# A change to a kernel

A Trainium2 kernel in raw Bass. Each change is traced through the code before it is run; then its result is given, and at the end why.

## The inputs

From the reference program:

~~~python
D_MODEL = 1024
BATCH = 1
SEQ = 256
DEPTH = 2
DEC_BATCH = 8
DEC_SEQ = 1
PAST_LEN = 1024
PAGE_SIZE = 128
BRANCH_W = D_MODEL // 2
HEAD_DIM = 64
ROPE_THETA = 500000.0
EPS = 1e-6
NEG = -1e30
FORCE = 1e9
Q_BLOCK = 128
HG_HEADS = 4
HG_K = BRANCH_W // HG_HEADS
HG_V = BRANCH_W // HG_HEADS
HG_CHUNK = 64
DSA_HEADS = BRANCH_W // HEAD_DIM
DSA_KV_HEADS = 2
IDX_HEADS = 8
IDX_DIM = 64
DSA_TOPK = 256
NSA_HEADS = BRANCH_W // HEAD_DIM
NSA_KV_HEADS = 2
CMP_BLOCK = 32
CMP_STRIDE = 16
CMP_HIDDEN = HEAD_DIM
SEL_BLOCK = 64
SEL_TOPN = 16
WINDOW = 512
DSA_KV_W = DSA_KV_HEADS * HEAD_DIM
NSA_KV_W = NSA_KV_HEADS * HEAD_DIM
IN_SPLITS = (
    HG_HEADS * HG_K, HG_HEADS * HG_K, HG_HEADS * HG_V, BRANCH_W,
    DSA_HEADS * HEAD_DIM, DSA_KV_W, DSA_KV_W, IDX_HEADS * IDX_DIM, IDX_DIM, IDX_HEADS, BRANCH_W,
    NSA_HEADS * HEAD_DIM, NSA_KV_W, NSA_KV_W, NSA_KV_W, NSA_KV_W, NSA_KV_W, NSA_KV_W, NSA_HEADS * 3, BRANCH_W,
    D_MODEL, D_MODEL, D_MODEL,
)
def setup_inputs(seed: int = 0) -> dict:
    key = jax.random.key(seed)
    ks = jax.random.split(key, 20)
    nrm = lambda k, shape, scale: scale * jax.random.normal(k, shape, jnp.float32)
    n_pages = PAST_LEN // PAGE_SIZE
    n_used = DEC_BATCH * n_pages
    n_phys = n_used + (n_used + 3) // 4
    page_table = jax.random.permutation(ks[2], n_phys)[:n_used].reshape(DEC_BATCH, n_pages).astype(jnp.int32)
    wc = min(WINDOW, PAST_LEN)
    return {
        'x_prompt': nrm(ks[0], (BATCH, SEQ, D_MODEL), 1.0),
        'x_sample': nrm(ks[1], (DEC_BATCH, DEC_SEQ, D_MODEL), 1.0),
        'cache_kv': nrm(ks[3], (DEPTH, n_phys, PAGE_SIZE, CACHE_W), 1.0),
        'page_table': page_table,
        'state_win': nrm(ks[4], (DEPTH, DEC_BATCH, wc, WIN_W), 1.0),
        'state_hgrn': nrm(ks[5], (DEPTH, DEC_BATCH, HG_HEADS, HG_K, HG_V), 0.3),
        'norm_g': 1.0 + nrm(ks[6], (DEPTH, D_MODEL), 0.02),
        'w_in': nrm(ks[7], (DEPTH, D_MODEL, IN_COLS), D_MODEL ** -0.5),
        'hgrn_lb_logits': nrm(ks[8], (DEPTH, HG_HEADS * HG_K), 0.5),
        'hgrn_onorm_g': 1.0 + nrm(ks[9], (DEPTH, HG_HEADS * HG_V), 0.02),
        'dsa_qk_norm_g': 1.0 + nrm(ks[10], (DEPTH, 2, HEAD_DIM), 0.02),
        'dsa_idx_k_norm_g': 1.0 + nrm(ks[11], (DEPTH, IDX_DIM), 0.02),
        'nsa_qk_norm_g': 1.0 + nrm(ks[12], (DEPTH, 4, HEAD_DIM), 0.02),
        'nsa_cmp_pe': nrm(ks[13], (DEPTH, 2, CMP_BLOCK, HEAD_DIM), 0.1),
        'nsa_cmp_w1': nrm(ks[14], (DEPTH, 2, CMP_BLOCK * HEAD_DIM, CMP_HIDDEN), (CMP_BLOCK * HEAD_DIM) ** -0.5),
        'nsa_cmp_b1': nrm(ks[15], (DEPTH, 2, CMP_HIDDEN), 0.01),
        'nsa_cmp_w2': nrm(ks[16], (DEPTH, 2, CMP_HIDDEN, HEAD_DIM), CMP_HIDDEN ** -0.5),
        'w_branch': nrm(ks[17], (DEPTH, 3, BRANCH_W, D_MODEL), BRANCH_W ** -0.5),
        'w_out': nrm(ks[18], (DEPTH, D_MODEL, D_MODEL), D_MODEL ** -0.5),
    }
def setup_inputs(seed=0):
    import zlib
    import numpy as np
    out = dict(_drawn_inputs(seed))
    spreads = {}
    factors = {'hgrn_onorm_g': 5.776,
     'dsa_qk_norm_g': 7.088,
     'dsa_idx_k_norm_g': 6.094,
     'nsa_qk_norm_g': 4.405,
     'nsa_cmp_pe': 5.228,
     'nsa_cmp_b1': 43.758}
    for name, (base, spread) in spreads.items():
        noise = np.random.default_rng([zlib.crc32(name.encode()), seed]).standard_normal(out[name].shape)
        drawn = base * np.exp(spread * noise) if base else spread * noise
        out[name] = jnp.asarray(drawn.astype(out[name].dtype))
    for name, factor in factors.items():
        out[name] = (out[name] * factor).astype(out[name].dtype)
    return out
~~~

## The kernel

This version passes the check below. Parts that the changes do not touch are left out, as marked.

~~~python
import numpy as np
import concourse.bass as bass
from concourse import mybir
from contextlib import ExitStack
F32 = mybir.dt.float32
I32 = mybir.dt.int32
ALU = mybir.AluOpType
ACT = mybir.ActivationFunctionType
AXX = mybir.AxisListType.X
D = 1024
LP = 256
NS = 8
LT = LP + NS
DEPTH = 2
PAST = 1024
PAGE = 128
NPG = PAST // PAGE
BW = D // 2
HD = 64
NH = 8
KD = D // 128
TOPK_P, TOPK_S = 64, 256
CB, CS = 32, 16
NCP = (LP - CB) // CS + 1
NCS = (PAST - CB) // CS + 1
SB = 64
NSEL = PAST // SB + 1
WIN = 512
CW = 832
NEG, FORCE, TAKEN = -1e30, 1e9, -3e38
EPS = 1e-6
SCALE = HD ** -0.5
ROWS = NS * NH
NU = 5
NW = NS * NU
ST = CS // 2
NBLK = PAST // CS
NPB = LP // CS
C_HQ, C_HF, C_HI, C_HG = 0, 512, 1024, 1536
C_DQ, C_DK, C_IQ, C_IK, C_DG = 2048, 2560, 2816, 3328, 3400
C_NQ, C_NCK, C_NSK, C_NWK, C_NBG, C_NG, C_MA = 3912, 4424, 4680, 4936, 5192, 5216, 5728
Z_IQ, Z_DQ, Z_NQ, Z_IK, Z_DK, Z_NCK, Z_NSK, Z_NWK, Z_NCV, Z_IW, Z_NBG, Z_DV, Z_NSV, Z_HQ = (
    0, 4, 8, 12, 13, 14, 15, 16, 17, 18, 19, 20, 21, 24)
NZ = 28
def _pair(name, col, z, g, kind="T"):
    segs = [(col + 128 * g, 128), (col + 256 + 128 * g, 128)]
    return (name, segs, [(kind, z + 2 * g, 0, 128), (kind, z + 2 * g + 1, 128, 128)])
SLABS = [
# ... lines 49 to 67 left out
PAIRS = ("iq", "dq", "nq", "g1", "g2")
GROUPS = {"iq": (Z_IQ, 4, False, None), "k": (Z_IK, 5, True, [2, 1, 4, 5, 6]),
          "dq": (Z_DQ, 4, True, [0] * 4), "nq": (Z_NQ, 4, True, [3] * 4)}
FRONT = ["iq0", "iq1", "ikw", "rot iq", "dkv", "n1", "n2", "n3", "dq0", "ss k", "dq1", "rot k", "nq0", "ss dq", "nq1", "rot dq"]
SQUARES = {GROUPS[n][0] + i: (b, i, n) for n, b in (("k", 0), ("dq", 1), ("nq", 0)) for i in range(GROUPS[n][1])}
BACK = ["hf0", "hf1", "hq0", "hq1", "hi0", "hi1"]
GATES = ["g00", "g01", "g10", "g11", "g20", "g21"]
GATE_JOBS = [(n, j) for n in GATES for j in range(2)]
GATE_SLABS = [(f"m{_a}{i}", "mix", _a, i) for _a in range(3) for i in range(4)]
GATE_SLABS += [(f"b{_a}{i}", "branch", _a, i) for _a in range(3) for i in range(2)]
NMIX = 3 * KD
OUT_SLABS = [(f"o{i}", "out", 0, i) for i in range(4)]
SLAB_OF = {s[0]: s for s in SLABS}
STREAM = ([n for n in FRONT + BACK + GATES if n in SLAB_OF] + [s[0] for s in GATE_SLABS] + [s[0] for s in OUT_SLABS])
NSLOT = 3
def slab_dmas(name):
    if name in SLAB_OF:
        return len(SLAB_OF[name][1]) * (2 if name[:2] in PAIRS else 1)
    if name[0] == "b":
        return 1 if name[1] == "0" else 2
    return 1
SLOT_AT, SLOT_USES, SLOT_DMAS = {}, [0] * NSLOT, [0] * NSLOT
# ... lines 90 to 94 left out
JOB_AT, LAST_JOB, NJOB = {}, {}, 0
# ... lines 96 to 102 left out
LAST_USE = {}
# ... lines 104 to 106 left out
LAST_IN_SLOT = {SLOT_AT[_n][0]: _n for _n in STREAM}
CONST = {}
# ... lines 109 to 115 left out
NCONST = _off
NFIRST = 4 * 128
# ... lines 118 to 163 left out
def branch_gate_rows():
    m = np.zeros((24, 3, 4, 128), np.float32)
    for h in range(NH):
        for c in range(3):
            m[h * 3 + c, c, h % 4, (h // 4) * HD:(h // 4 + 1) * HD] = 1
    return m.reshape(24, 12 * 128)
def hybrid_step(nc, x_prompt, x_sample, cache_kv, page_table, state_win, state_hgrn, norm_g, w_in,
# ... lines 171 to 174 left out
    with ctx:
        def sb(name, shape, dt=F32):
            return ctx.enter_context(nc.sbuf_tensor(name, shape, dt))
        def sem(name):
            return ctx.enter_context(nc.semaphore(name))
# ... lines 180 to 186 left out
        Y = sb("Y", [128, 3, 4, LT])
        QF = sb("QF", [128, 3, 64])
        QC = sb("QC", [128, 2, NS * (ROWS + NH)])
# ... lines 190 to 193 left out
        NQ = PAST // 4
# ... lines 195 to 217 left out
        ARENA = 30680
        arena = sb("arena", [128, ARENA])
        def at(off, *shape, rows=128):
            n = int(np.prod(shape))
            assert off + n <= ARENA, (off, shape)
            v = arena[0:rows, off:off + n]
            if len(shape) == 2:
                v = v.rearrange("p (a b) -> p a b", a=shape[0])
            if len(shape) == 3:
                v = v.rearrange("p (a b c) -> p a b c", a=shape[0], b=shape[1])
            if len(shape) == 4:
                v = v.rearrange("p (a b c d) -> p a b c d", a=shape[0], b=shape[1], c=shape[2])
            return v
        Z = at(0, NZ, LT)
# ... lines 232 to 234 left out
        VD = at(18208, NS, 128)
        HSQ = at(26528, 4 * LT)
        HO = at(25472, 4, LT)
        HV = at(10656, 3, BW)
        RL = at(12192, 2, 384)
        acc = at(12960, 384)
        msk = at(13728, 384)
        QI = at(13344, 4 * 80)
        iwS = at(13664, NS)
        ikst = at(14112, 2, NPG, 2 * HD)
        RI = at(14112, PAST // 2)
# ... lines 246 to 249 left out
        SQ = (at(18208, 5, LT), at(22168, 4, LT))
        T1 = at(19528, 5, LT)
        T2 = at(20848, 5, LT)
        S = at(14112, NS, 4, 128)
        E_ = at(18208, 4, LP)
        D_ = at(19232, 4, LP)
        M_ = at(20256, 2, 1024)
# ... lines 257 to 259 left out
        AT = at(25472, 3, 4, 128)
        SX = (at(18208, 2, 512), at(19232, 2, 1024))
        PT = (at(21280, 2, 512), at(16128, 2, 1024))
        OC = at(22816, 3, 4, LP)
        SC = at(25888, 2, NH, NCP)
        XP = at(12192, 2, ST, 2 * NPB + 2)
# ... lines 266 to 270 left out
        PTC = at(10656, NH, LP)
        nbs = at(14112, LT)
        gsel = at(14376, 12, 128)
        V = at(0, NS, NPG, 2, 128)
        cT = at(8192, 2, 2, ST, 4 * NBLK)
        Vw = at(16384, NS, 4, 128)
        kst = at(18432, 4, 2, 512)
        kws = at(22528, 2, 4, 128)
        KT = at(23552, 2, 512)
# ... lines 280 to 283 left out
        CV = at(26592, NS, 128)
# ... lines 285 to 291 left out
        SS = at(20480, PAST + 8)
        SW = at(21512, WIN + 8)
# ... lines 294 to 301 left out
        spill = nc.dram_tensor("spill", [2, 128, KD * LT], F32, kind="Internal").ap()
        xr = at(24000, 2, D)
        xsr = at(26048, D)[0:NS]
        SQX = at(18208, KD, LT)
        rstd = at(23500, LT)
        def K(name, rows=128):
            o, w = CONST[name]
            return cst[0:rows, o:o + w]
# ... lines 310 to 312 left out
        ps = ctx.enter_context(nc.psum_tensor("ps", [128, 8, 512], F32))
        all_steps = []
        class Steps:
            def __init__(self, name, steps, lead=0):
                self.sem, self.steps, self.done, self.lead = sem(name), list(steps), 0, lead
                self.n = len(self.steps)
                all_steps.append(self)
            def __call__(self, r, step):
                return r * self.n + (self.steps.index(step) + 1 + self.lead * self.n)
            def before(self, r, step):
                assert self.lead
                return r * self.n + (self.steps.index(step) + 1)
            def mark(self, step):
                assert self.steps[self.done % len(self.steps)] == step, (step, self.steps, self.done)
                self.done += 1
                return 1
# ... lines 329 to 362 left out
        LV = list(range(9))
# ... lines 364 to 367 left out
        GH = [(t, g) for t in range(2) for g in range(2)]
# ... lines 369 to 385 left out
        GR = list(range(NS // 2))
# ... lines 387 to 399 left out
        HEADS = (0, 4, 1, 5, 2, 6, 3, 7)
# ... lines 401 to 405 left out
        def values(a, t):
            return (row[:, t, 128:256], row[:, t, 704:832], wrow[:, t, 128:256])[a]
        def slab_view(name):
            slot = SLOT_AT[name][0]
            k = 4 if name[0] == "b" else KD
            return slab[:, slot, :].rearrange("p (k c) -> p k c", k=k)
# ... lines 412 to 438 left out
        def blocks_of(s, k, u):
            return cT[halves[u], s // 2 % 2, :, :, :].rearrange("p v t (g b n) -> p v g b n t", g=2, b=2)[:, :, :, s % 2, 16 * k:16 * k + 16, :]
        def pairs_of(bank, g, u):
            return ps[halves[g], bank, :].rearrange("p (v n t u) -> p v n t u", v=2, t=ST, u=2)[:, :, :, :, u]
        def key_and_selected(pg, c):
            return bass.AP(pg.tensor, pg[:, c:c + 128].offset, [pg.ap[0], [576, 2], [1, 128]], runtime_checks=pg.runtime_checks)
        def page_numbers(engine, odd):
            return {(s, i): engine.value_load(pt[0:1, s * NPG + i:s * NPG + i + 1], min_val=0, max_val=cache_kv.shape[1] - 1)
                    for s in range(NS) for i in range(odd, NPG, 2)}
        def page_rows(l, page):
            return cache_kv[bass.ds(l, 1), bass.ds(page, 1), :, :].rearrange("a b p c -> p (a b) c")[:, 0]
        def load_index_keys(engine, l, pair, pages):
            u = pair % 2
            engine.wait_ge(skey_p.sem, skey_p(l, f"T {pair - 2}") if pair >= 2 else skey_p.before(l, f"T {pair + 2}"))
            for i in range(NPG):
                for h in range(2):
                    if (2 * pair + h, i) in pages:
                        engine.dma_start(ikst[:, u, i, h * HD:h * HD + HD], page_rows(l, pages[2 * pair + h, i])[:, 256:320])\
                            .then_inc(ik_in[u][i % 2], 16)
        def load_keys(engine, l, s, odd, pages):
            for k in range(4):
                u = s * 4 + k
                pg = page_rows(l, pages[s, 2 * k + odd])
                if s:
                    engine.wait_ge(pg_p.sem, pg_p(l, f"T {(s - 1) * NU + k}"))
                engine.dma_start(kst[:, u % 4, odd, 0:128], pg[:, 0:128]).then_inc(page_in[u % 4][odd], 16)
                engine.dma_start(kst[:, u % 4, odd, 128:512], pg[:, 320:704]).then_inc(page_in[u % 4][odd], 16)
        def load_values(engine, l, s, odd, pages):
            for k in range(4):
                pg = page_rows(l, pages[s, 2 * k + odd])
                engine.dma_start(V[:, s, 2 * k + odd, :, :], key_and_selected(pg, 128)).then_inc(v_in[odd], 16)
        def first_keys(engine, l, odd, pages):
            engine.wait_ge(at_p.sem, at_p(l, "o 21"))
            load_keys(engine, l, 0, odd, pages)
            load_values(engine, l, 0, odd, pages)
        def window_values(engine, l, s):
            sw = state_win[l, s].rearrange("(t p) c -> p t c", t=4)
            engine.dma_start(Vw[:, s, :, :], sw[:, :, 128:256]).then_inc(v_in[1], 16)
# ... lines 477 to 482 left out
            def small_loads(l):
                l1 = bass.ds(l, 1)
                sp.dma_start(norm_row, norm_g[l1, :].rearrange("a (k p) -> (a k) p", k=KD)).then_inc(small_in, 16)
                sp.dma_start(gho[:, :], hgrn_onorm_g[l1, :].rearrange("a (h v) -> v (a h)", h=4)).then_inc(small_in, 16)
                sp.dma_start(gains_row[0:2, :], dsa_qk_norm_g[l1].rearrange("a g d -> (a g) d")).then_inc(small_in, 16)
                sp.dma_start(gains_row[2:3, :], dsa_idx_k_norm_g[l1]).then_inc(small_in, 16)
                sp.dma_start(gains_row[3:7, :], nsa_qk_norm_g[l1].rearrange("a g d -> (a g) d")).then_inc(small_in, 16)
                sp.dma_start(pe_row, nsa_cmp_pe[l1].rearrange("a k s d -> s (a k) d")).then_inc(small_in, 16)
                sp.dma_start(b1[0:HD, :], nsa_cmp_b1[l1].rearrange("a k d -> d (a k)")).then_inc(small_in, 16)
                for i, (kv, c) in enumerate(((0, 0), (0, HD), (1, 0))):
                    sp.dma_start(w2[:, i, c:c + HD], nsa_cmp_w2[l, kv]).then_inc(small_in, 16)
# ... lines 494 to 649 left out
        def is_T(job):
            return job[0] not in "VS"
        @block.tensor
        def _(pe):
# ... lines 654 to 656 left out
            def small_transposes(l):
                pe.wait_ge(small_in, l * 160 + 160)
                nc.tensor.transpose(ps[:, 7, 0:71], small_row[0:71, :], ident[0:71, 0:71]).then_inc(norm_p.sem, norm_p.mark("small"))
            def sum_squares(l, k):
                pe.wait_ge(norm_a.sem, norm_a(l, f"sq {k}"))
                last = mm(ps[:, 6, 0:LT], ones, SQX[:, k, :], start=(k == 0), stop=(k == KD - 1))
                if k == KD - 1:
                    last.then_inc(norm_p.sem, norm_p.mark("sum"))
# ... lines 665 to 675 left out
            for l in range(DEPTH):
# ... lines 677 to 764 left out
                def dots(n):
                    if n >= 2:
                        pe.wait_ge(pidx_a.sem, pidx_a(l, f"relu {n - 2}"))
                    h = HEADS[n]
                    r, j, bank = halves[h // 4], h % 4, 4 + n % 2
                    mm(ps[:, bank, 0:128], Z[r, Z_IQ + j, 0:128], Z[r, Z_IK, 0:128], start=True, stop=True)
                    mm(ps[:, bank, 128:384], Z[r, Z_IQ + j, 128:256], Z[r, Z_IK, 0:256], start=True, stop=True)\
                        .then_inc(pidx_p.sem, pidx_p.mark(f"dot {n}"))
                def key_transposes(pair):
                    u = pair % 2
                    for i in range(2):
                        pe.wait_ge(ik_in[u][i], (l * 2 + pair // 2 + 1) * NPG * 16)
                    if pair >= 2:
                        pe.wait_ge(skey_a.sem, skey_a(l, f"T {pair - 2}"))
                    for i in range(NPG):
                        last = nc.tensor.transpose(ps[:, 2 + 2 * u + i // 4, (i % 4) * 128:(i % 4) * 128 + 128], ikst[:, u, i, :], ident)
                    last.then_inc(skey_p.sem, skey_p.mark(f"T {pair}"))
                def key_scores(pair):
                    pe.wait_ge(skey_a.sem, skey_a(l, f"T {pair}"))
                    for i, h2 in enumerate(halves):
                        last = mm(ps[h2, 6, :], QI[:, pair * ROWS:(pair + 1) * ROWS], ikT[:, pair % 2, i * 512:i * 512 + 512],
                                  start=(pair == 0), stop=(pair == 3))
                    last.then_inc(skey_p.sem, skey_p.mark(f"dot {pair}"))
# ... lines 788 to 819 left out
                def arrived(name):
                    slot, use, dmas = SLOT_AT[name]
                    pe.wait_ge(slab_in[slot], (l * SLOT_DMAS[slot] + dmas) * 16)
                    return slab_view(name)
                def mix(bank, after=None):
                    n = next(mixes)
                    if after is not None:
                        pe.wait_ge(mx_a.sem, mx_a(l, f"m {after}"))
                    a, d = n // KD, n % KD
                    v = arrived(f"m{a}{d // 2}")
                    for k in range(KD):
                        last = mm(ps[:, bank, 0:LT], v[:, k, (d % 2) * 128:(d % 2) * 128 + 128], hT[:, k, :], start=(k == 0), stop=(k == KD - 1))
                    last.then_inc(mx_p.sem, mx_p.mark(f"m {n}"))
                def mixed(n):
                    pe.wait_ge(mx_a.sem, mx_a(l, f"m {n}"))
# ... lines 835 to 898 left out
                def outer(i):
                    for h in range(4):
                        last = mm(ps[:, (2, 3, 6, 7)[h], :], HK[eight[h], :], VD[eight[h], 4 * i:4 * i + 4, :], start=True, stop=True)
                    last.then_inc(hg_p.sem, hg_p.mark(f"kv {i}"))
# ... lines 903 to 913 left out
                def scores(a, t):
                    _, zq, zk = attn[a]
                    for j in range(4):
                        for g, r in enumerate(halves):
                            q = Z[r, zq + j, t * 128:t * 128 + 128]
                            if t == 0:
                                last = mm(ps[:, g, j * 128:j * 128 + 128], q, Z[r, zk, 0:128], start=True, stop=True)
                            else:
                                last = mm(ps[:, 2 + 2 * g + j // 2, (j % 2) * 256:(j % 2) * 256 + 256], q, Z[r, zk, 0:256], start=True, stop=True)
                    last.then_inc(at_p.sem, at_p.mark(f"s {a}{t}"))
# ... lines 924 to 1012 left out
                def page_scores(w):
                    s, j = w // NU, w % NU
                    pe.wait_ge(pg_a.sem, pg_a(l, f"K {w}"))
                    first, end = s == 0, s == NS - 1
                    if j < 4:
                        for a, h in enumerate(halves):
                            last = mm(ps[h, j // 2, (j % 2) * 256:(j % 2) * 256 + 256], QC[:, a, s * ROWS:(s + 1) * ROWS],
                                      KT[:, w % 2, a * 256:(a + 1) * 256], start=first and j % 2 == 0, stop=end and j % 2 == 1)
                    else:
                        for i, h in enumerate(halves):
                            last = mm(ps[h, 2, 0:256], QC[:, 1, s * ROWS:(s + 1) * ROWS], KT[:, w % 2, i * 256:(i + 1) * 256], start=first, stop=end)
                    last.then_inc(pg_p.sem, pg_p.mark(f"s {w}"))
                def taken_from(w):
                    pe.wait_ge(pg_v.sem, pg_v(l, f"C {w}"))
                    pe.wait_ge(pg_a.sem, pg_a(l, f"C {w}"))
                def compress(g, part):
                    kv = part // 2
                    for t in range(4 * (part % 2), 4 * (part % 2) + 4):
                        last = mm(ps[:, 7, kv * 256:(kv + 1) * 256], w1[:, kv, t, :], cT[:, g % 2, kv, t, :], start=(t == 0), stop=(t == ST - 1))
                    if part == 3:
                        last.then_inc(dc_p.sem, dc_p.mark(f"h {g}"))
                def compressed(g):
                    pe.wait_ge(dc_a.sem, dc_a(l, f"hid {g}"))
                    for x in range(2):
                        mm(ps[:, 7, 0:2 * NCS], w2[:, x, :], hid[:, 0, x].rearrange("p b n -> p (b n)"), start=(x == 0), stop=(x == 1))
                    for b in range(2):
                        for x in range(2):
                            o = 128 + 128 * b + HD * x
                            last = mm(ps[0:NCS, 7, o:o + HD], hid[:, 1, x, b, :], w2[:, 2, 0:HD], start=True, stop=True)
                    last.then_inc(dc_p.sem, dc_p.mark(f"w {g}"))
                for w in range(NW):
# ... lines 1044 to 1048 left out
                    if j < 4:
# ... lines 1050 to 1053 left out
                        for bank, cols in ((kb, (0, 384)), (kb + 1, (128, 256))):
                            for a, c in enumerate(cols):
                                for i in range(2):
                                    o = a * 256 + i * 128
                                    last = nc.tensor.transpose(ps[:, bank, o:o + 128], kst[:, u % 4, i, c:c + 128], ident)
                    else:
                        pe.wait_ge(win_in[s % 2], (l * 4 + s // 2 + 1) * 16)
# ... lines 1061 to 1157 left out
                def rows_again(k):
                    pe.wait_ge(nx_v.sem, nx_v(l + 1, f"x {k}"))
                    c = slice((k % 4) * 128, (k % 4) * 128 + 128)
                    for t in range(2):
                        last = nc.tensor.transpose(ps[:, 4 + 2 * t + k // 4, c], xT[:, k, t * 128:t * 128 + 128], ident)
                    last.then_inc(y_p.sem, y_p.mark(f"y {k}"))
# ... lines 1164 to 1184 left out
        IW_SCALE = NH ** -0.5 * HD ** -0.5
        taken = float(np.float32(TAKEN))
        @block.scalar
        def _(act):
            A = nc.scalar.activation
            def copy(out, in_, scale=1.0):
                return A(out, in_, ACT.Copy, scale=scale)
            def silu_gates(a):
                y = Y[:, a].rearrange("p a j t -> p (a j t)")
                A(y, y, ACT.Silu)
            act.sem_inc(proj_free, 2)
            for l in range(DEPTH):
# ... lines 1197 to 1249 left out
                def roots(name):
                    n = GROUPS[name][1]
                    act.wait_ge(grp_p.sem, grp_p(l, f"ss {name}"))
                    A(T1[:, 0:n, :], ps[:, 2:2 + n, 0:LT], ACT.Ln, bias=epsb[:, :])
                    act.drain()
                    A(T1[:, 0:n, :], T1[:, 0:n, :], ACT.Exp, scale=-0.5).then_inc(grp_a.sem, grp_a.mark(f"rs {name}"))
# ... lines 1256 to 1279 left out
                def relus(n):
                    act.wait_ge(pidx_p.sem, pidx_p(l, f"dot {n}"))
                    if n >= 2:
                        act.wait_ge(pidx_v.sem, pidx_v(l, f"acc {n - 2}"))
                    A(RL[:, n % 2, :], ps[:, 4 + n % 2, 0:384], ACT.Relu).then_inc(pidx_a.sem, pidx_a.mark(f"relu {n}"))
                def take_keys(pair):
                    act.wait_ge(skey_p.sem, skey_p(l, f"T {pair}"))
                    if pair >= 2:
                        act.wait_ge(skey_p.sem, skey_p(l, f"dot {pair - 2}"))
                    copy(ikT[:, pair % 2, :].rearrange("p (b c) -> p b c", b=2), ps[:, 2 + 2 * (pair % 2):4 + 2 * (pair % 2), :])\
                        .then_inc(skey_a.sem, skey_a.mark(f"T {pair}"))
                relus(0)
                relus(1)
                take_keys(0)
                relus(2)
                relus(3)
                evacuate("hq1", 0)
                for n in range(4, NH):
                    relus(n)
                evacuate("hq1", 1)
                act.drain().then_inc(hg_a.sem, hg_a.mark("gates"))
                take_keys(1)
                take_keys(2)
                act.wait_ge(hg_v.sem, hg_v(l, "f"))
                A(D_, fT[:, :, 0:LP], ACT.Ln).then_inc(hg_a.sem, hg_a.mark("ln"))
                evacuate("hi0")
                take_keys(3)
                DE = (E_, D_)
                act.wait_ge(hg_v.sem, hg_v(l, "d 0"))
                A(E_, E_, ACT.Exp).then_inc(hg_a.sem, hg_a.mark("e 0"))
                evacuate("hi1", 0)
                act.wait_ge(skey_p.sem, skey_p(l, "dot 3"))
                A(RI, ps[:, 6, :], ACT.Relu).then_inc(sidx_a.sem, sidx_a.mark("relu"))
                evacuate("hi1", 1)
                gates = iter(GATE_JOBS)
                mixes = iter(range(NMIX))
                def take(bank, func=ACT.Copy):
                    n = next(mixes)
                    act.wait_ge(mx_p.sem, mx_p(l, f"m {n}"))
                    A(mix_at[n], ps[:, bank, 0:LT], func).then_inc(mx_a.sem, mx_a.mark(f"m {n}"))
                for i in range(1, 9):
                    act.wait_ge(hg_v.sem, hg_v(l, f"d {i}"))
                    A(DE[i % 2], DE[i % 2], ACT.Exp).then_inc(hg_a.sem, hg_a.mark(f"e {i}"))
                    evacuate(*next(gates))
                act.wait_ge(hg_p.sem, hg_p(l, "a 7"))
                copy(AT[:, 2, :, :], ps[:, 6, :].rearrange("p (h t) -> p h t", h=4)).then_inc(hg_a.sem, hg_a.mark("far"))
                evacuate(*next(gates))
                act.wait_ge(hg_p.sem, hg_p(l, "o"))
                for t in range(2):
                    last = copy(HO[:, :, t * 128:t * 128 + 128], ps[:, 6 + t, :].rearrange("p (h t) -> p h t", h=4))
                last.then_inc(hg_a.sem, hg_a.mark("o"))
                evacuate(*next(gates))
                act.wait_ge(hg_p.sem, hg_p(l, "kfT"))
                copy(M_[:, 1, :].rearrange("p (b c) -> p b c", b=2), ps[:, 2:4, :]).then_inc(hg_a.sem, hg_a.mark("kfT"))
                act.wait_ge(hg_p.sem, hg_p(l, "kd"))
                copy(HK[all4], ps[all4, 5, 0:128]).then_inc(hg_a.sem, hg_a.mark("kd"))
                evacuate(*next(gates))
                act.wait_ge(hg_p.sem, hg_p(l, "sfin"))
                copy(cb[:, :, 0:128], ps[:, 4, :].rearrange("p (h v) -> p h v", h=4)).then_inc(hg_a.sem, hg_a.mark("sfin"))
                evacuate(*next(gates))
                act.drain()
                silu_gates(slice(0, 2))
                act.wait_ge(hg_p.sem, hg_p(l, "od"))
                copy(od[all4], ps[all4, 5, 128:256]).then_inc(hg_a.sem, hg_a.mark("od"))
                act.wait_ge(hg_p.sem, hg_p(l, "odT"))
                copy(HO[:, :, seq_cols], ps[:, 4, 0:128].rearrange("p (h s) -> p h s", h=4)[:, :, 0:NS]).then_inc(hg_a.sem, hg_a.mark("odT"))
                act.drain()
                A(HSQ, HO.rearrange("p h t -> p (h t)"), ACT.Square).then_inc(hg_a.sem, hg_a.mark("sq"))
                take(0)
                act.wait_ge(hg_p.sem, hg_p(l, "ss"))
                hsq = HSQ.rearrange("p (i c) -> p i c", i=3)
                A(hsq[:, 0:2, :], ps[:, 4:6, 0:352], ACT.Ln, scale=1.0 / 128, bias=epsb[:, :])
                A(hsq[:, 2, :], ps[:, 1, 0:352], ACT.Ln, scale=1.0 / 128, bias=epsb[:, :]).then_inc(hg_a.sem, hg_a.mark("ln ss"))
                act.drain()
                A(HSQ, HSQ, ACT.Exp, scale=-0.5).then_inc(hg_a.sem, hg_a.mark("rs"))
                def exps(a):
                    for t, g in GH:
                        act.wait_ge(at_v.sem, at_v(l, f"s {a}{t}{g}"))
                        x = SX[t][:, g, :].rearrange("p (j s) -> p j s", j=4)
                        c = 8 * t + 4 * g
                        for j in range(4):
                            A(x[:, j, :], x[:, j, :], ACT.Exp, bias=st[:, c + j:c + j + 1], accum_out=sa[:, c + j:c + j + 1])
                        act.drain().then_inc(at_a.sem, at_a.mark(f"e {a}{t}{g}"))
                        if a == 0 and (t, g) != (0, 0):
                            take((6, 7, 6)[2 * t + g - 1])
                        if a and t:
                            take((6, 0)[g])
                exps(0)
                for a in range(3):
                    for t, g in GH:
                        act.wait_ge(at_p.sem, at_p(l, f"t {a}{t}{g}"))
                        if a:
                            act.wait_ge(at_p.sem, at_p(l, f"o {a - 1}{t}"))
                        elif t:
                            act.wait_ge(hs_out, l * 16 + 16)
                        else:
                            act.wait_ge(hg_out, l * 16 + 16)
                        b, n = ((g, 1), (2 + 2 * g, 2))[t]
                        copy(PT[t][:, g, :].rearrange("p (b c) -> p b c", b=n), ps[:, b:b + n, :]).then_inc(at_a.sem, at_a.mark(f"pt {a}{t}{g}"))
                    if a < 2:
                        exps(a + 1)
                for kv in range(2):
                    act.wait_ge(cp_p.sem, cp_p(l, f"h {kv}"))
                    copy(hB[:, kv, :], ps[HD:128, kv, 0:2 * NPB + 2]).then_inc(cp_a.sem, cp_a.mark(f"hb {kv}"))
                silu_gates(slice(2, 3))
                for kv in range(2):
                    act.wait_ge(cp_v.sem, cp_v(l, f"sum {kv}"))
                    A(hidP[:, kv, :], hS[:, kv, 0:2 * NPB], ACT.Silu, bias=hbias[0:HD, kv:kv + 1]).then_inc(cp_a.sem, cp_a.mark(f"hid {kv}"))
                take(2)
                for kv in range(2):
                    act.wait_ge(cp_p.sem, cp_p(l, f"out {kv}"))
                    if kv == 0:
                        last = copy(ckP[:, 0:NCP], ps[:, 4, 0:NCP])
                    else:
                        last = copy(cvP[0:NCP, :], ps[0:NCP, 5, 0:128])
                    last.then_inc(cp_a.sem, cp_a.mark(f"out {kv}"))
                take(3)
                take(2)
                act.wait_ge(cp_v.sem, cp_v(l, "s"))
                A(SC, SC, ACT.Exp).then_inc(cp_a.sem, cp_a.mark("e"))
                take(3)
                take(2)
                act.wait_ge(cp_p.sem, cp_p(l, "t"))
                copy(PTC[0:NCP].rearrange("p h t -> p (h t)").rearrange("p (b c) -> p b c", b=4), ps[0:NCP, 0:4, :]).then_inc(cp_a.sem, cp_a.mark("t"))
                for q in range(4):
                    last = A(nbs[32 * q:32 * q + 24, :], Z[32:56, Z_IW, :], ACT.Exp, scale=-1.0)
                last.then_inc(cp_a.sem, cp_a.mark("nb"))
                for bank in (7, 5, 6, 7):
                    take(bank)
                def shift(g):
                    act.wait_ge(dc_p.sem, dc_p(l, f"h {g}"))
                    copy(hbd, ps[HD:128, 7, :].rearrange("p (x n) -> p x n", x=8)[:, :, 1:]).then_inc(dc_a.sem, dc_a.mark(f"hb {g}"))
                def hidden(g):
                    act.wait_ge(dc_v.sem, dc_v(l, f"sum {g}"))
                    for kv in range(2):
                        last = A(hid[:, kv].rearrange("p g b n -> p (g b) n"), hsd[:, 4 * kv:4 * kv + 4, :], ACT.Silu, bias=hbias[0:HD, kv:kv + 1])
                    last.then_inc(dc_a.sem, dc_a.mark(f"hid {g}"))
                def take_compressed(g):
                    act.wait_ge(dc_p.sem, dc_p(l, f"w {g}"))
                    copy(ckd[:, 2 * g:2 * g + 2, :].rearrange("p b n -> p (b n)"), ps[:, 7, 0:2 * NCS])
                    copy(CV[0:NCS, 2 * g:2 * g + 2, :].rearrange("p b n -> p (b n)"), ps[0:NCS, 7, 128:384]).then_inc(dc_a.sem, dc_a.mark(f"c {g}"))
                for w in range(NW):
                    s, j = w // NU, w % NU
                    act.wait_ge(pg_p.sem, pg_p(l, f"T {w}"))
                    if w >= 2:
                        act.wait_ge(pg_p.sem, pg_p(l, f"s {w - 2}"))
                    copy(KT[:, w % 2, :], ps[:, 3 + 2 * (w % 2), :]).then_inc(pg_a.sem, pg_a.mark(f"K {w}"))
                    if w == 0:
                        act.wait_ge(spill_out[1], l * 16 + 16)
                    if j < 4:
                        if s % 2 == 0 and s >= 4 and j == 0:
                            act.wait_ge(dc_p.sem, dc_p(l, f"h {s // 2 - 2}"))
                        for u in range(2):
                            last = copy(blocks_of(s, j, u)[:, :, 1], pairs_of(4 + 2 * (w % 2), 1, u))
                        last.then_inc(pg_a.sem, pg_a.mark(f"C {w}"))
                    if s % 2 == 0 and s >= 2 and j == 3:
                        shift(s // 2 - 1)
                    if s % 2 == 0 and s >= 2 and j == 4:
                        hidden(s // 2 - 1)
                    if s % 2 == 1 and s >= 3 and j == 2:
                        take_compressed((s - 3) // 2)
                act.wait_ge(pg_p.sem, pg_p(l, f"s {NW - 1}"))
                copy(SS[:, 0:PAST].rearrange("p (b c) -> p b c", b=2), ps[:, 0:2, :], SCALE)
                for i, h in enumerate(halves):
                    copy(SW[0:ROWS, i * 256:(i + 1) * 256], ps[h, 2, 0:256], SCALE)
                act.drain().then_inc(dc_a.sem, dc_a.mark("scores"))
                shift(3)
                take(6)
                hidden(3)
                take_compressed(3)
                act.wait_ge(dc_v.sem, dc_v(l, "s cmp"))
                A(sc4[0:ROWS, 0:NCS], sc4[0:ROWS, 0:NCS], ACT.Exp, bias=st[0:ROWS, 40:41], accum_out=sa[0:ROWS, 40:41])
                act.drain().then_inc(dc_a.sem, dc_a.mark("e cmp"))
                take(6)
                act.wait_ge(dc_p.sem, dc_p(l, "t cmp"))
                copy(PTc[0:NCS, :], ps[0:NCS, 4, 0:ROWS]).then_inc(dc_a.sem, dc_a.mark("t cmp"))
                take(6)
                act.wait_ge(dc_v.sem, dc_v(l, "masked"))
                A(SW[0:ROWS, 0:WIN + 1], SW[0:ROWS, 0:WIN + 1], ACT.Exp, bias=st[0:ROWS, 44:45], accum_out=sa[0:ROWS, 44:45])
                act.drain().then_inc(dc_a.sem, dc_a.mark("e w"))
                A(SS[:, 0:PAST + 1], SS[:, 0:PAST + 1], ACT.Exp, bias=st[:, 43:44], accum_out=sa[:, 43:44])
                act.drain().then_inc(dc_a.sem, dc_a.mark("e"))
                take(5)
                act.wait_ge(dc_p.sem, dc_p(l, "PT"))
                for i in range(2):
                    copy(PTd[:, 8 * i:8 * i + 8, :].rearrange("p i r -> p (i r)"), ps[:, 2 + 4 * i, :])
                copy(PTd[:, 16:20, :].rearrange("p i r -> p (i r)"), ps[:, 4, 0:256])
                copy(pn8, ps[0:NS, 4, 256:448])
                act.drain().then_inc(dc_a.sem, dc_a.mark("PT"))
                take(3)
                act.drain()
                for a in range(3):
                    if a < 2:
                        act.wait_ge(back_in[a], l * 16 + 16)
                        x = sig[a]
                    else:
                        x = raw[2]
                    A(x, x, ACT.Sigmoid).then_inc(ga_a.sem, ga_a.mark(f"sg {a}"))
                take(3, ACT.Sigmoid)
                take(5, ACT.Sigmoid)
            for t in range(2):
                act.wait_ge(y_p.sem, y_p(0, f"y {4 * t + 3}"))
                copy(xr[:, 0, t * 512:t * 512 + 512], ps[:, 4 + t, :]).then_inc(y_a.sem, y_a.mark(f"y {t}"))
        @block.vector
        def _(ve):
            TT, TS, STT, TC = nc.vector.tensor_tensor, nc.vector.tensor_scalar, nc.vector.scalar_tensor_tensor, nc.vector.tensor_copy
            RED = nc.vector.tensor_reduce
            def rest():
                ve.memset(spare[:, :], 0.0)
            ve.memset(epsb[:, :], EPS)
            ve.memset(lbl[:, DEPTH, :], 0.0)
            ve.memset(lb[:, :], 0.0)
            ve.memset(lb1[:, :], 1.0)
            ve.memset(sa[:, :], 0.0)
            ve.memset(tkv[:, :], 0.0)
            for q, h in enumerate(quarter):
                ve.memset(sgn[h, :], -1.0 if q in (1, 2) else 1.0)
            ve.drain().then_inc(init_done, 1)
            for k in range(KD):
                ve.wait_ge(nx_p.sem, nx_p(0, f"xT {k}"))
                TC(xT[:, k, :], ps[:, k, 0:LT]).then_inc(nx_v.sem, nx_v.mark(f"x {k}"))
            def small(l):
                ve.wait_ge(norm_p.sem, norm_p(l, "small"))
                TC(gx[:, :], ps[:, 7, 32:32 + KD])
                for h in halves:
                    TC(gains[h, :], ps[0:HD, 7, 64:71])
                    for a, r in enumerate(halves):
                        TC(peT[h, a, :], ps[r, 7, 0:CB])
                ve.drain().then_inc(norm_v.sem, norm_v.mark("small"))
            def lower_bounds():
                ve.wait_ge(lb_in, 32)
                ve.wait_ge(consts_in, 16)
                RED(st[:, 0:4], lbl[:, 0:DEPTH, :].rearrange("p l h -> p h l"), AXX, ALU.max)
                ve.drain()
                TT(lbl[:, 0:DEPTH, :], lbl[:, 0:DEPTH, :], st[:, 0:4].unsqueeze(1).to_broadcast([128, DEPTH, 4]), ALU.subtract).then_inc(lb_v, 1)
                ve.wait_ge(lb_a, 1)
                RED(st[:, 0:4], lbl[:, 0:DEPTH, :].rearrange("p l h -> p h l"), AXX, ALU.add)
                ve.drain()
                nc.vector.reciprocal(st[:, 4:8], st[:, 0:4])
                ve.drain()
                TT(lbl[:, 0:DEPTH, :], lbl[:, 0:DEPTH, :], st[:, 4:8].unsqueeze(1).to_broadcast([128, DEPTH, 4]), ALU.mult)
                ve.drain().then_inc(x_ready, 1)
            small(0)
            for l in range(DEPTH):
                ve.wait_ge(norm_a.sem, norm_a(l, "rstd"))
                for k in range(KD):
                    STT(hT[:, k, :], xT[:, k, :], gx[:, k:k + 1], rstd, ALU.mult, ALU.mult).then_inc(norm_v.sem, norm_v.mark(f"hT {k}"))
                if l == 0:
                    lower_bounds()
                for name in ("iq", "k", "dq", "nq"):
                    z, n, normed, cols = GROUPS[name]
                    x = Z[:, z:z + n, :]
                    if normed:
                        ve.wait_ge(grp_a.sem, grp_a(l, f"rs {name}"))
                        for i in range(n):
                            c = cols[i]
                            last = STT(Z[:, z + i, :], Z[:, z + i, :], gains[:, c:c + 1], T1[:, i, :], ALU.mult, ALU.mult)
                        ve.drain().then_inc(grp_v.sem, grp_v.mark(f"zn {name}"))
                    ve.wait_ge(grp_p.sem, grp_p(l, f"rot {name}"))
                    TT(T1[:, 0:n, :], x, cosb(n), ALU.mult)
                    TT(T2[:, 0:n, :], ps[:, 2:2 + n, 0:LT], sinb(n), ALU.mult)
                    ve.drain()
                    TT(x, T1[:, 0:n, :], T2[:, 0:n, :], ALU.add).then_inc(grp_v.sem, grp_v.mark(f"zr {name}"))
                ve.wait_ge(rows_a.sem, rows_a(l, "rows"))
                rest()
                ve.drain()
                qf = QF[:, :, :].rearrange("p a (s h) -> p a s h", s=NS)
                for g, h in enumerate(halves):
                    hh = slice(4 * g, 4 * g + 4)
                    TC(qf[0:HD, 0, :, hh], Z[h, Z_IQ:Z_IQ + 4, seq_cols].rearrange("p j s -> p s j"))
                    TC(qf[h, 1, :, hh], Z[h, Z_DQ:Z_DQ + 4, seq_cols].rearrange("p j s -> p s j"))
                    TC(qf[h, 2, :, hh], Z[h, Z_NQ:Z_NQ + 4, seq_cols].rearrange("p j s -> p s j"))
                for i, z in enumerate((Z_DK, Z_NSK, Z_NWK)):
                    TC(kn[:, i, :], Z[:, z, seq_cols])
                    TC(vn[:, i, :], values(i, 2)[0:NS])
                ve.drain()
                for a in range(2):
                    TC(QC[:, a, :].rearrange("p (b x) -> p b x", b=NS)[:, :, 0:NH], qf[:, 1 + a, :, :])
                ve.drain().then_inc(sidx_v.sem, sidx_v.mark("qf"))
                i8 = ident[0:NS, 0:NH]
                TT(iwD, Z[0:NH, Z_IW, seq_cols].unsqueeze(2).to_broadcast([NH, NS, NH]), i8.unsqueeze(1).to_broadcast([NH, NS, NH]), ALU.mult)\
                    .then_inc(sidx_v.sem, sidx_v.mark("iwd"))
                ve.memset(QI, 0.0)
                ve.drain()
                qi = QI.rearrange("p (a x) -> p a x", a=4)
                for u, h2 in enumerate(halves):
                    for g, h in enumerate(halves):
                        TC(qi[h2, :, u * NH + 4 * g:u * NH + 4 * g + 4], Z[h, Z_IQ:Z_IQ + 4, LP + u:LT:2].rearrange("p j a -> p a j"))
                ve.wait_ge(sidx_p.sem, sidx_p(l, "iwb"))
                STT(iwS, ps[:, 6, 0:NS], IW_SCALE, K("own_s"), ALU.mult, ALU.mult)
                ve.drain().then_inc(sidx_v.sem, sidx_v.mark("iws"))
                for n, h in enumerate(HEADS):
                    ve.wait_ge(pidx_a.sem, pidx_a(l, f"relu {n}"))
                    for t, c in enumerate((slice(0, 128), slice(128, 384))):
                        STT(acc[:, c], RL[:, n % 2, c], iwP[:, t, h:h + 1], causal[:, c] if n == 0 else acc[:, c], ALU.mult, ALU.add)
                    ve.drain().then_inc(pidx_v.sem, pidx_v.mark(f"acc {n}"))
                def top_keys(c):
                    for _ in range(TOPK_P // 8):
                        nc.vector.max(top8[:, :], acc[:, c])
                        ve.drain()
                        nc.vector.match_replace(acc[:, c], top8[:, :], acc[:, c], taken)
                        ve.drain()
                ve.wait_ge(sidx_a.sem, sidx_a(l, "new"))
                TT(i2, i2, iwB[0:NS, :], ALU.mult)
                ve.drain()
                TT(i2, i2, K("seq_rows", NS), ALU.mult)
                ve.drain()
                ve.memset(scores_in[0:96, NQ:NQ + 1], taken)
                RED(scores_in[eight[3], NQ:NQ + 1], i2, AXX, ALU.add)
                ve.drain().then_inc(sidx_v.sem, sidx_v.mark("new"))
                top_keys(slice(0, 128))
                ve.wait_ge(hg_a.sem, hg_a(l, "gates"))
                for h in range(4):
                    TS(kT[:, h, :], kT[:, h, :], lb1[:, h:h + 1], None, ALU.mult)
                    TS(fT[:, h, :], fT[:, h, :], lb1[:, h:h + 1], lb[:, h:h + 1], ALU.mult, ALU.add)
                ve.memset(AT[:, 0:2, :, :], 0.0)
                ve.drain().then_inc(hg_v.sem, hg_v.mark("f"))
                top_keys(slice(128, 384))
                TS(msk, acc, taken, NEG, ALU.not_equal, ALU.mult)
                ve.drain()
                TT(msk, msk, causal, ALU.add)
                ve.drain().then_inc(pidx_v.sem, pidx_v.mark("mask"))
                ve.wait_ge(hg_a.sem, hg_a(l, "ln"))
                for h in range(4):
                    nc.vector.tensor_tensor_scan(cb[:, h, :], K("chunk_reset"), D_[:, h, :], 0.0, ALU.mult, ALU.add)
                ve.drain()
                DE = (E_, D_)
                q, k = Z[:, Z_HQ:Z_HQ + 4, 0:LP], kT[:, :, 0:LP]
                tot = cb.rearrange("p h (c t) -> p h c t", c=4)[:, :, :, 63]
                def decays(i):
                    d = DE[i % 2]
                    if i <= 6:
                        w = 1 << i
                        b = cb.rearrange("p h t -> p (h t)").rearrange("p (n z w) -> p n z w", z=2, w=w)
                        o = d.rearrange("p h t -> p (h t)").rearrange("p (n z w) -> p n z w", z=2, w=w)
                        mid = b[:, :, 0, w - 1:w].to_broadcast([128, 1024 // (2 * w), w])
                        TT(o[:, :, 0, :], mid, b[:, :, 0, :], ALU.subtract)
                        if i < 6:
                            TT(o[:, :, 1, :], b[:, :, 1, :], mid, ALU.subtract)
                        else:
                            TC(o[:, :, 1, :], b[:, :, 1, :])
                    else:
                        b = cb.rearrange("p h (c t) -> p h c t", c=4)
                        o = d.rearrange("p h (c t) -> p h c t", c=4)
                        T = lambda c: tot[:, :, c:c + 1].to_broadcast([128, 4, 64])
                        m = 4 if i == 8 else 2
                        TT(o[:, :, 0:m, :], tot[:, :, 0:m].unsqueeze(3).to_broadcast([128, 4, m, 64]), b[:, :, 0:m, :], ALU.subtract)
                        if i == 7:
                            TC(o[:, :, 2, :], b[:, :, 2, :])
                            TT(o[:, :, 3, :], b[:, :, 3, :], T(2), ALU.add)
                            ve.drain()
                            TT(o[:, :, 0, :], o[:, :, 0, :], T(1), ALU.add)
                        else:
                            TT(st[:, 0:4], tot[:, :, 3], tot[:, :, 2], ALU.add)
                            ve.drain()
                            TT(st[:, 4:8], st[:, 0:4], tot[:, :, 1], ALU.add)
                            TT(o[:, :, 2, :], o[:, :, 2, :], T(3), ALU.add)
                            TT(o[:, :, 1, :], o[:, :, 1, :], st[:, 0:4].unsqueeze(2).to_broadcast([128, 4, 64]), ALU.add)
                            ve.drain()
                            TT(o[:, :, 0, :], o[:, :, 0, :], st[:, 4:8].unsqueeze(2).to_broadcast([128, 4, 64]), ALU.add)
                    ve.drain().then_inc(hg_v.sem, hg_v.mark(f"d {i}"))
                def merge(i, banks, level):
                    ve.wait_ge(hg_p.sem, hg_p(l, "a diag" if i < 0 else f"a {i}"))
                    rest()
                    for t in range(2):
                        nc.vector.copy_predicated(AT[:, t, :, :], lvl[:, level:level + 1, :].to_broadcast([128, 4, 128]),
                                                  ps[:, banks + t, :].rearrange("p (h t) -> p h t", h=4))
                    ve.drain().then_inc(hg_v.sem, hg_v.mark("a diag" if i < 0 else f"a {i}"))
                def left_out(rounds):
                    for n in rounds:
                        x = unsorted if n else scores_in
                        nc.vector.max(sorted_[all4, 8 * n:8 * n + 8], x[all4])
                        ve.drain()
                        if n < TOPK_S // 8 - 1:
                            nc.vector.match_replace(unsorted[all4], sorted_[all4, 8 * n:8 * n + 8], x[all4], taken)
                            ve.drain()
                def best_of_pairs():
                    for a in (0, 2):
                        TC(pairs_[eight[a]], sorted_[eight[a + 1]])
                    ve.drain()
                    for a, best in ((0, ALU.max), (2, ALU.min)):
                        STT(sorted_[eight[a]], pairs_[eight[a]], -1.0, sorted_[eight[a]], ALU.mult, best)
                    ve.drain()
                def sort_pairs():
                    r, x, o = slice(0, 64 + NS), sorted_, pairs_
                    d = NQ // 2
                    while d:
                        xs, os = (v[r].rearrange("p (n z d) -> p n z d", z=2, d=d) for v in (x, o))
                        TT(os[:, :, 0, :], xs[:, :, 0, :], xs[:, :, 1, :], ALU.max)
                        TT(os[:, :, 1, :], xs[:, :, 0, :], xs[:, :, 1, :], ALU.min)
                        ve.drain()
                        x, o, d = o, x, d // 2
                def threshold():
                    one = eight[0]
                    TC(pairs_[one], sorted_[eight[2]])
                    for q in (1, 2):
                        ve.memset(scores_in[quarter[q], NQ:NQ + 1], -taken)
                    ve.drain()
                    STT(pairs_[one], pairs_[one], -1.0, sorted_[one], ALU.mult, ALU.max)
                    ve.drain()
                    RED(tkv[one, 0:1], pairs_[one], AXX, ALU.min)
                    ve.drain()
                    for q in range(1, 4):
                        TC(tkv[eight[q], 0:1], tkv[one, 0:1])
                    ve.drain()
                def compared():
                    TS(dropped[all4], scores_in[all4], sgn[all4], tkv[all4, 0:1], ALU.mult, ALU.is_lt)
                    TS(equal[all4], scores_in[all4], sgn[all4], tkv[all4, 0:1], ALU.mult, ALU.is_equal)
                    ve.drain()
                    RED(tkv[all4, 2:3], dropped[all4], AXX, ALU.add)
                    RED(tkv[all4, 3:4], equal[all4], AXX, ALU.add)
                    ve.drain()
# ... lines 1692 to 1706 left out
                def dropped_ties():
                    nc.vector.tensor_tensor_scan(rank[all4], ones[all4, 0:1].to_broadcast([96 + NS, NQ + 1]), equal[all4], 0.0, ALU.mult, ALU.add)
                    ve.drain()
                    STT(equal[all4], rank[all4], tkv[all4, 1:2], equal[all4], ALU.is_gt, ALU.mult)
                    ve.drain()
                    TT(dropped[all4], dropped[all4], equal[all4], ALU.add)
                    ve.drain().then_inc(sidx_v.sem, sidx_v.mark("left out"))
# ... lines 1714 to 1768 left out
                def out_of_psum(a, t):
                    ve.wait_ge(at_p.sem, at_p(l, f"o {a}{t}"))
                    o, c = ps[:, 6 + t, :].rearrange("p (j t) -> p j t", j=4), slice(t * 128, t * 128 + 128)
                    last = TT(Y[:, 1, :, c], o, Y[:, 1, :, c], ALU.mult) if a == 0 else TC(OC[:, a, :, c], o)
                    last.then_inc(at_v.sem, at_v.mark(f"ev {a}{t}"))
                def normalised(a):
                    for t, g in GH:
                        ve.wait_ge(at_a.sem, at_a(l, f"e {a}{t}{g}"))
                        c, n = 8 * t + 4 * g, 128 * (t + 1)
                        x = SX[t][:, g, :].rearrange("p (j s) -> p j s", j=4)
                        nc.vector.reciprocal(st[:, 16 + c:20 + c], sa[:, c:c + 4])
                        ve.drain()
                        TT(x, x, st[:, 16 + c:20 + c].unsqueeze(2).to_broadcast([128, 4, n]), ALU.mult)
                        ve.drain().then_inc(at_v.sem, at_v.mark(f"n {a}{t}{g}"))
# ... lines 1783 to 1818 left out
                ve.drain()
                nc.vector.reciprocal(st[:, 32:48], st[:, 16:32])
                ve.drain()
                TT(scb, scb, st[:, 32:48].unsqueeze(2).to_broadcast([128, 16, NCP]), ALU.mult)
# ... lines 1823 to 1830 left out
                ve.drain()
                nc.vector.reciprocal(nbs[0:120, :], nbs[0:120, :]).then_inc(cp_v.sem, cp_v.mark("nb"))
                ve.wait_ge(cp_p.sem, cp_p(l, "o"))
                for g, r in enumerate(halves):
# ... lines 1835 to 1847 left out
                def join(g):
                    ve.wait_ge(dc_a.sem, dc_a(l, f"hb {g}"))
                    TT(hsd, ps[0:HD, 7, :].rearrange("p (x n) -> p x n", x=8)[:, :, 0:NCS], hbd, ALU.add).then_inc(dc_v.sem, dc_v.mark(f"sum {g}"))
# ... lines 1851 to 1894 left out
                ve.wait_ge(dc_a.sem, dc_a(l, "e cmp"))
                nc.vector.reciprocal(c40, sa[0:ROWS, 40:41])
                ve.drain()
                TS(c4, c4, c40, None, ALU.mult).then_inc(dc_v.sem, dc_v.mark("n cmp"))
# ... lines 1899 to 1923 left out
                ve.wait_ge(dc_a.sem, dc_a(l, "e w"))
                nc.vector.reciprocal(st[0:ROWS, 47:48], sa[0:ROWS, 44:45])
                ve.drain()
                TS(SW[0:ROWS, 0:WIN + 1], SW[0:ROWS, 0:WIN + 1], st[0:ROWS, 47:48], None, ALU.mult)
                ve.wait_ge(dc_a.sem, dc_a(l, "e"))
                nc.vector.reciprocal(st[:, 46:47], sa[:, 43:44])
                ve.drain()
                TS(SS[:, 0:PAST + 1], SS[:, 0:PAST + 1], st[:, 46:47], None, ALU.mult)
# ... lines 1932 to 1988 left out
_INS = ['x_prompt', 'x_sample', 'cache_kv', 'page_table', 'state_win', 'state_hgrn', 'norm_g', 'w_in',
        'hgrn_lb_logits', 'hgrn_onorm_g', 'dsa_qk_norm_g', 'dsa_idx_k_norm_g', 'nsa_qk_norm_g', 'nsa_cmp_pe',
        'nsa_cmp_w1', 'nsa_cmp_b1', 'nsa_cmp_w2', 'w_branch', 'w_out']
_OUTS = [(1, LP, D), (NS, 1, D), (DEPTH, 1, LP, CW), (DEPTH, 1, LP, 256), (DEPTH, 1, 4, 128, 128),
         (DEPTH, NS, 1, CW), (DEPTH, NS, WIN, 256), (DEPTH, NS, 4, 128, 128)]
def kernel(**inputs):
# ... lines 1995 to 2003 left out
    for name, a in given.items():
        arrays[f"in_{name}_dram"] = a
        args.append(nc.dram_tensor(f"in_{name}_dram", a.shape, _mybir.dt.from_np(a.dtype), kind="ExternalInput").ap())
    for i, shape in enumerate(_OUTS):
        args.append(nc.dram_tensor(f"out_{i}_dram", shape, _mybir.dt.float32, kind="ExternalOutput").ap())
# ... lines 2009 to 2012 left out
~~~

## The check

Each version is built for the chip and then run in the instruction-level simulator with its race detector on. The run must end, and the outputs must be finite and agree with the reference within bounds. A version can fail by a data race, a semaphore race, a deadlock, NaN or inf, wrong values, a read of memory that it has not written, or a refusal by the build. The simulator fills memory that was never written with NaN and refuses most reads of bytes that still belong to an earlier tile.

## Change 1, to the kernel above

~~~diff
--- before.py
+++ after.py
@@ -1486,6 +1486,7 @@
             RED = nc.vector.tensor_reduce
             def rest():
                 ve.memset(spare[:, :], 0.0)
+            nc.vector.transpose(cT[:, 0, 0, 0:2, 0:128], kst[:, 0, :, 0:128])
             ve.memset(epsb[:, :], EPS)
             ve.memset(lbl[:, DEPTH, :], 0.0)
             ve.memset(lb[:, :], 0.0)
~~~

### Trace

1. The diff has one hunk. In the vector block, after `def rest()` and before `ve.memset(epsb[:, :], EPS)`, it adds `nc.vector.transpose(cT[:, 0, 0, 0:2, 0:128], kst[:, 0, :, 0:128])`. It touches the `arena` ranges named `cT` (written) and `kst` (read). No semaphore, PSUM bank, loop or allocation changes, and it runs once, outside `for l in range(DEPTH)`.

2. Shapes. `cT = at(8192, 2, 2, ST, 4 * NBLK)` with ST = 8 and NBLK = 64 is [128, 2, 2, 8, 256], so the output slice is [128, 2, 128]. Its columns are 8192..8319 and 8448..8575. `kst = at(18432, 4, 2, 512)` gives an input slice of [128, 2, 128], columns 18432..18559 and 18944..19071. Both stay under ARENA = 30680, and the ranges do not overlap. Counts match at 256 elements per partition.

3. Is the instruction legal for its engine? Both operands are fp32 in SBUF and start at partition 0, at 4-byte aligned addresses. The Trainium skill, on the Vector engine, describes its transpose as SBUF to SBUF in 32x32 blocks. The 128 partitions, the 128 columns and the flattened 256 columns are all multiples of 32. There is a single tensor input, so no quadrant mismatch arises. The skill does not say whether a 3-D pattern is accepted here. A refusal by the builder remains possible, but nothing printed shows one.

4. Who writes `kst` before this read? The printed writer is `load_keys`: `engine.dma_start(kst[:, u % 4, odd, 0:128], pg[:, 0:128]).then_inc(page_in[u % 4][odd], 16)`. For layer 0 it is reached from `first_keys`, after `engine.wait_ge(at_p.sem, at_p(l, "o 21"))`. That step belongs to the third attention branch of layer 0. It needs projections, which need `hT`, which the vector engine writes much later in its own queue. So this writer cannot precede the transpose.

5. Could another arena view have filled columns 18432..19071 first? SQX is at 18208 with width 8 * 264 = 2112, so it covers 18208..20319 and includes all of the input. Its squares take `xT` as their evident source, and `xT` is filled by `TC(xT[:, k, :], ps[:, k, 0:LT])`, later in this same vector queue. SQ[0], T1, VD, E_ and SX[0] also cross parts of the range, but all carry layer work that follows the norm. The early input views are `xr` at 24000..26047 and `xsr` at 26048..27071, which miss it. The constants sit in `cst`, and the weight slabs sit in `slab`; neither is an arena view.

6. Does a wait stand before the transpose? The lines before it in the vector block are only aliases and the body of `rest`, which is defined but not called. No `wait_ge` or drain precedes it, so nothing here could order a producer ahead even if one existed. The source is therefore unwritten on every schedule, and the simulator has NaN there.

7. Does the write to `cT` collide with later users? The output at 8192..8575 is later reused, for instance by the layer's `blocks_of` copies. The transpose is followed by `ve.drain().then_inc(init_done, 1)`, then by the `nx_v` increments. Early squares into SQX depend on `xT`, so they follow that drain through `nx_v`, and the write-after-read on 18432..19071 closes with it. The first arena writers near 8192 come from projection work that needs `hT`, also behind the drain. No race shows in the printed lines.

8. Would the garbage in `cT` reach an output? `compress` reads `cT[:, g % 2, kv, t, :]` only after the page copies have rewritten their blocks: sequences 0 and 1, with four page pairs of 16 blocks each, cover all 256 columns. The values are probably overwritten, so wrong outputs are not the main danger. That does not rescue the read, because the fault lies in the instruction's own input.

9. Waits and counts elsewhere are unchanged: there is no new `mark`, so the Steps sequences keep their order and a deadlock has no source.

10. Weighing: the certain fault is the first vector instruction reading `kst` bytes that nobody has written. It is met at the very start, before any arithmetic or output. A build refusal over the 3-D transpose pattern is possible but unsupported. The forecast is a failure by an uninitialised read.

Verdict before the run: it reads memory that it has not written, or goes out of bounds (chance of passing: 5 in 100).

### Result

The version read memory that it had not written, or went out of bounds.

~~~text
RuntimeError: Attempt to read data for sbuf tensor arena (id: 38) accessed memory that's uninitialized
~~~

## Trying a fix

Steps 4 to 6 found this fault: the message's uninitialised tensor `arena` is the `kst` slice, columns 18432 to 18559 and 18944 to 19071. A repair must write exactly those bytes, with a wait or an explicit drain, before the transpose; no loaded keys exist that early.

~~~diff
--- before.py
+++ after.py
@@ -1487,4 +1487,6 @@
             def rest():
                 ve.memset(spare[:, :], 0.0)
+            ve.memset(kst[:, 0, :, 0:128], 0.0)
+            ve.drain()
             nc.vector.transpose(cT[:, 0, 0, 0:2, 0:128], kst[:, 0, :, 0:128])
             ve.memset(epsb[:, :], EPS)
~~~

The memset covers the same access pattern that the transpose reads, and the drain completes it first. Users of these columns that depend on `xT` come after the later `init_done` drain, through `nx_v`. No count or allocation changes. The remaining risks are that the transpose rejects its three-dimensional pattern once its read succeeds, or that a left-out early writer shares these arena ranges. Both seem less likely than a pass. Chance of passing: 82 in 100.

The patched version passed the check.

The run confirms that writing the source before the transpose ends the refusal, and that the transpose builds with this pattern; it was not run on a chip. The patch cures the unwritten read and keeps the transpose, but the transpose now carries only zeros, and no printed line shows a use for them. "A repair must write exactly those bytes" is false: a wider write covering them would also do. The drain between the two was not tested alone.

## Why change 1 failed

The simulator fills memory that was never written with NaN and refuses most reads of it, this `transpose`'s included, whichever view of the shared buffer names the bytes. Before the change the vector block opened with `ve.memset` calls, which read nothing, so no source had to be ready before its first `wait_ge`.

On a chip the failing version would move leftover bytes into `cT`. The repaired version leaves zeros there and passes, which fits the slots being rewritten before `compress`. Harm is therefore unlikely; the chip case is not run, and the vector half of the `cT` copies is left out.

The trace in hindsight. The forecast was right. Steps 4 and 6 decided it. One detail is false, in step 5: "SQ[0], T1, VD, E_ and SX[0] also cross parts of the range". `T1` starts at 19528, beyond the last source column 19071; the other four do cross. Step 5 also misses `Vw`, which covers 16384..20479 and holds input loaded by DMA, so its list of views over the range is incomplete. The conclusion is unaffected, since `window_values` loads that view only after `first_keys` has waited for "o 21", as in step 4. The patched version keeps the same transpose, so it settles step 3's doubt about a builder refusal and, for the simulator, step 7's doubt about a race on `cT`. Step 7's account of the first writers near 8192, and what steps 5 and 7 say of the squares into `SQX`, rested on left-out lines. Step 8's rewriting of all 256 columns did so in part, since only the scalar engine's copies are printed.

To carry over. When an added instruction reads a view of a shared arena, find the writes that cover the columns it reads, under any view, and check that something orders them before the read.
